# A change to a kernel

A Trainium2 kernel in raw Bass. Each change is traced through the code before it is run; then its result is given, and at the end why.

## The inputs

From the reference program:

~~~python
D_MODEL = 1024
BATCH = 1
SEQ = 256
DEPTH = 2
MEM_LEN = 256
MLA_HEADS = 8
MLA_NOPE_DIM = 64
MLA_ROPE_DIM = 32
MLA_V_DIM = 64
Q_LORA_RANK = 384
KV_LORA_RANK = 256
ROPE_THETA = 10000.0
DIL_HEADS = 8
DIL_HEAD_DIM = 64
DIL_PATTERNS = ((128, 1), (512, 4), (2048, 16))
N_BUCKETS = 32
MAX_DISTANCE = 2048
X_HEADS = 4
X_HEAD_DIM = D_MODEL // X_HEADS
D_FF = 4 * D_MODEL
Q_BLOCK = 128
EPS = 1e-6
MLA_WIDTH = MLA_HEADS * MLA_V_DIM
DIL_WIDTH = DIL_HEADS * DIL_HEAD_DIM
MIX_WIDTH = MLA_WIDTH + DIL_WIDTH
MLA_QK_DIM = MLA_NOPE_DIM + MLA_ROPE_DIM
IN_WIDTH = Q_LORA_RANK + KV_LORA_RANK + MLA_ROPE_DIM + 3 * DIL_WIDTH
DEPTH_2 = 1
D_MIX = D_MODEL
HEAD_DIM = 64
SG_WIDTH = D_MIX // 2
SG_GROUPS = SG_WIDTH // HEAD_DIM
SG_CHUNK = 128
NSA_WIDTH = D_MIX - SG_WIDTH
NSA_HEADS = NSA_WIDTH // HEAD_DIM
NSA_KV_HEADS = 2
NSA_GROUP = NSA_HEADS // NSA_KV_HEADS
KV_WIDTH = NSA_KV_HEADS * HEAD_DIM
N_BRANCH = 3
CMP_BLOCK = 32
CMP_STRIDE = 16
CMP_HIDDEN = 256
SLC_BLOCK = 64
def setup_inputs(seed=0):
    out = dict(first_inputs(seed))
    for name, value in second_inputs(seed + 1).items():
        if name != "x":
            out[name + "_2"] = value
    return out
def setup_inputs(seed=0):
    import zlib
    import numpy as np
    out = dict(_drawn_inputs(seed))
    spreads = {}
    factors = {'norm_mix_g_2': 2.695,
     'sg_ln_g_2': 8.0,
     'sg_ln_b_2': 8.0,
     'sg_b_2': 2.82,
     'q_norm_g_2': 8.0,
     'k_norm_g_2': 8.0,
     'cmp_b1_2': 8.0,
     'cmp_b2_2': 8.0,
     'mix_out_g_2': 3.217,
     'norm_mem_g_2': 8.0,
     'mem_kv_norm_g_2': 8.0,
     'mem_q_norm_g_2': 8.0,
     'mem_k_norm_g_2': 8.0,
     'norm_ffn_g_2': 7.173}
    for name, (base, spread) in spreads.items():
        noise = np.random.default_rng([zlib.crc32(name.encode()), seed]).standard_normal(out[name].shape)
        drawn = base * np.exp(spread * noise) if base else spread * noise
        out[name] = __import__('jax').numpy.asarray(drawn.astype(out[name].dtype))
    for name, factor in factors.items():
        out[name] = (out[name] * factor).astype(out[name].dtype)
    return out
~~~

## The kernel

This version passes the check below. Parts that the changes do not touch are left out, as marked.

~~~python
from contextlib import ExitStack
import numpy as np
import concourse.bass as bass
from concourse import mybir
F32 = mybir.dt.float32
F32R = mybir.dt.float32r
I32 = mybir.dt.int32
ALU = mybir.AluOpType
ACT = mybir.ActivationFunctionType
AX = mybir.AxisListType
P = 128
T = 256
TI = T // P
D = 1024
KD = D // P
# ... lines 16 to 24 left out
HEADS = 8
# ... lines 26 to 29 left out
G_PRE_MIX, G_POST_MIX, G_MEM, G_PRE_X, G_POST_X, G_PRE_MLP, G_POST_MLP, G_Q, G_KV = (
# ... lines 31 to 76 left out
N_MIX, N_MEM, N_KV, N_FFN, N_B1, N_MQ, N_MK, N_SGB, N_Q, N_K, N_B2, N_POS, N_ROWS = (
    0, 8, 16, 24, 32, 36, 37, 38, 46, 47, 50, 52, 84)
N_CMP = 15
GELU_A, GELU_B = 0.044715, (2 / np.pi) ** 0.5
PER = {
    "slab_used": 64, "stat_mm": 7, "kpe_mm": 1, "scores": 16, "p_turned": 16, "pv": 16, "o_turned": 8,
    "first_bank": 5,
    "sumsq": 12,
    "slab_hi": 64, "act_hi": 32, "eps_sq": 3, "square": 24, "root": 7, "c_square": 1, "c_hi": 5, "kpe": 1,
    "v_evac": 6, "probs": 16, "pt_a": 8, "xkv_evac": 8, "o_hi": 8, "a_evac": 12, "h_sq": 16,
    "slab_lo": 64, "act_lo": 32, "rstd": 4, "back_inv": 3, "x_back": 8, "both_roots": 1, "gains": 1, "g_next": 1, "rope_k": 1, "z_evac": 20, "c_norm": 2,
    "c_lo": 5, "biased": 12, "neg_max": 16, "pt_v": 8, "o_evac": 8, "rinv": 8, "o_lo": 8,
    "x_part": 24, "x_new": 24, "up_scaled": 16, "h_lo": 16,
}
# ... lines 91 to 102 stand in the diff
     ("pv", 12), ("pv", 13), ("turn", 14), ("turn", 15), ("ot", 4), ("ot", 5), ("pv", 14), ("pv", 15),
# ... lines 104 to 110 stand in the diff
          ("mem", 2): ("mem2", 2), ("ot", 2): ("ot2", 10), ("slab", 19): ("w0", 2), ("hs", 6): ("hs6", 6),
          ("scores", 12): ("scores12", 14), ("ot", 4): ("ot4", 2), ("slab", 25): ("mo0", 2)}
TE_ORDER_2 = (
    [("pair", 0), ("stat", 0), ("slab", 2), ("slab", 3), ("slab", 4), ("hs", 0), ("sgw", 0), ("sgw", 1),
     ("slab", 5), ("slab", 6), ("hs", 1), ("hs", 2), ("slab", 7), ("cht", 0), ("slab", 8), ("slab", 9), ("cht", 1),
     ("slab", 10), ("hs", 3)]
    + [("scores", u) for u in range(4)] + [("slab", 11), ("slab", 12), ("turn", 0), ("scores", 4), ("turn", 1),
     ("pv", 0), ("scores", 5), ("turn", 2), ("pv", 1), ("slab", 13), ("turn", 3), ("pv", 2), ("turn", 4), ("pv", 3),
     ("slab", 14), ("turn", 5), ("pv", 4), ("pv", 5)]
    + [("vturn", 0), ("cscores", 0), ("cscores", 1)] + [("mem", b) for b in range(4)]
    + [("scores", u) for u in range(6, 10)] + [("slab", 15), ("sgu", 0), ("sgu", 1), ("slab", 16), ("hs", 4), ("hs", 5),
     ("cturn", 0), ("cpv", 0), ("cpv", 1), ("turn", 6), ("scores", 10), ("turn", 7), ("pv", 6), ("scores", 11),
     ("turn", 8), ("pv", 7), ("slab", 17), ("turn", 9), ("pv", 8), ("turn", 10), ("pv", 9), ("turn", 11), ("pv", 10),
     ("pv", 11), ("slab", 18)] + [("ot", b) for b in range(4)]
    + [("slab", s) for s in range(19, 23)] + [("pair", 23), ("stat", 1), ("hs", 6), ("hs", 7)]
    + [("scores", u) for u in range(12, 16)] + [("turn", 12), ("turn", 13), ("pv", 12), ("turn", 14), ("pv", 13),
     ("turn", 15), ("pv", 14), ("pv", 15)] + [("ot", 4), ("ot", 5)]
    + [("slab", 25), ("slab", 26), ("pair", 27), ("stat", 2)] + [("slab", s) for s in range(29, 51)]
    + [("out", 0)] + [("slab", s) for s in range(51, 55)] + [("out", 1)] + [("slab", s) for s in range(55, 59)]
# ... lines 130 to 157 left out
def bank_uses_2():
    uses = []
    for kind, n in TE_ORDER_2:
        if kind == "slab":
            uses += slab_banks_2(n)
        elif kind == "pair":
            uses += slab_banks_2(n) + slab_banks_2(n + 1)
        elif kind == "scores":
            uses.append((f"scores{n}", "biased" if n < 12 else "probs", n + 1))
        elif kind == "turn":
            uses.append((f"turn{n}", *pt_signal(n)))
        elif kind == "pv":
# ... lines 170 to 176 left out
        else:
            signal = {"stat": "root", "sgw": "sgw_evac", "hs": "hs_root", "vturn": "vblk", "cht": "ch_evac",
                      "cscores": "c_biased", "sgu": "sgu_evac", "cturn": "cturn_evac", "ot": "o_lo", "out": "out_evac"}[kind]
# ... lines 180 to 195 left out
def slab_banks(s):
# ... lines 197 to 200 left out
    if s < 9:
        return [(f"z{s}", "v_evac", 2 * (s - 6))]
    if s < 11:
        return [(f"uq{b}", "z_evac", 9 + b) for b in (2 * (s - 9), 2 * (s - 9) + 1)]
    if s == 11:
        return [("uk0", "z_evac", 14), ("uk1", "z_evac", 16), ("uv0", "v_evac", 5), ("uv1", "v_evac", 6)]
# ... lines 207 to 214 left out
def bank_uses():
    uses = []
    for kind, n in TE_ORDER:
        if kind in ("slab", "half"):
# ... lines 219 to 221 left out
        elif kind == "pair":
# ... lines 223 to 225 left out
        elif kind == "kpe":
            uses.append(("kpe", "kpe", 1))
        elif kind == "scores":
            uses.append((f"scores{n}", "biased", n + 1) if n < 12 else (f"scores{n}", "probs", n + 1))
        elif kind == "turn":
            uses.append((f"turn{n}", *pt_signal(n)))
        elif kind == "ot":
            uses.append((f"ot{n}", "o_lo", n + 1))
# ... lines 234 to 252 left out
def build(nc, A, out):
    ctx = ExitStack()
    with ctx:
        def sem(name):
            return ctx.enter_context(nc.semaphore(name))
        def sb(name, shape, dt=F32, on=ctx):
            return on.enter_context(nc.sbuf_tensor(name, shape, dt))
# ... lines 260 to 268 left out
        toep = sb("toep", [P, HEADS, T])
# ... lines 270 to 280 left out
        rstd = sb("rstd", [P, T + TI])
# ... lines 282 to 289 left out
        with early:
# ... lines 291 to 293 left out
            v_dil = sb("v_dil", [P, TI, 512], on=early)
            o_tok = sb("o_tok", [P, TI, 512], on=early)
            o_hi = sb("o_hi", [P, KD, T], F32R, on=early)
# ... lines 297 to 305 left out
        sig = {name: sem(name) for name in PER}
        raw_loaded = [sem(f"raw_loaded{r}") for r in range(RAW)]
        i_load = {n: sem("i_" + n) for n in ("cst", "x", "mem", "gains", "pos", "relb", "rows", "skew", "toep", "gains_2",
# ... lines 309 to 322 left out
        def value(name, layer, n):
            return layer * PER[name] + (n + (PER[name] if name in CREDIT else 0))
# ... lines 325 to 416 left out
        def split_hi(act, layer, s):
            loads = s // RAW + 1 + (second(layer) and s >= 3)
            act.wait_ge(raw_loaded[s % RAW], layer * (16 * 32) + 16 * loads)
            if 64 * layer + s >= RING:
                act.wait_ge(sig["slab_used"], value("slab_used", layer, s - RING + 1))
            pieces = split_views_2 if second(layer) else split_views
            views = pieces(s if s < 64 else 0, w_hi[:, slot(layer, s)], raw[:, s % RAW])
            for n, (d, r) in enumerate(views):
                ins = act.activation(d, r, ACT.Copy)
            ins.then_inc(sig["slab_hi"], 1)
        def split_lo(dve, layer, s):
            dve.wait_ge(sig["slab_hi"], value("slab_hi", layer, s + 1))
            sp = s if s < 64 else 0
            pieces = split_views_2 if second(layer) else split_views
            for (d, r), (h, _) in zip(pieces(sp, w_lo[:, slot(layer, s)], raw[:, s % RAW]),
                                      pieces(sp, w_hi[:, slot(layer, s)], raw[:, s % RAW])):
                ins = dve.tensor_tensor(d, r, h.bitcast(F32), ALU.subtract)
            ins.then_inc(sig["slab_lo"], 1)
# ... lines 435 to 441 left out
        def bank(use, layer=0):
            return banks[(INDEX_2 if second(layer) else INDEX)[use] % N_BANKS]
# ... lines 444 to 464 left out
        def columns_slab(pe, layer, s, o, src_hi, src_lo, ready=None, first=True, last=True):
# ... lines 466 to 474 left out
            ins.then_inc(sig["slab_used"], 1)
        def slab_pair(pe, layer, s, names, ready):
# ... lines 477 to 506 left out
            ins.then_inc(sig["slab_used"], 2)
        def half_slab(pe, layer, s, o, src_hi, src_lo, half):
# ... lines 509 to 517 left out
            if half:
                ins.then_inc(sig["slab_used"], 1)
        def rows_slab(pe, layer, s, o, src_hi, src_lo):
# ... lines 521 to 527 left out
            ins.then_inc(sig["slab_used"], 1)
# ... lines 529 to 544 left out
        latents = vx[:, :, :].rearrange("p i n -> p (i n)").rearrange("p (k t) -> p k t", t=T)
# ... lines 546 to 579 left out
        def _(sp):
            for name in CREDIT:
                sp.sem_inc(sig[name], PER[name])
            sp.dma_start(ident, A["shape_constants"][:, C_IDENT:C_IDENT + P]).then_inc(i_load["ident"], 16)
            sp.dma_start(q_t[:, :, :].rearrange("p a b -> p (a b)").rearrange("p (i n) -> p i n", i=TI),
                         A["x"][0].rearrange("(i p) n -> p i n", p=P)).then_inc(i_load["x"], 16)
            sp.dma_start(k_t[:, :, :].rearrange("p a b -> p (a b)").rearrange("p (i n) -> p i n", i=TI),
                         A["mem"][0].rearrange("(i p) n -> p i n", p=P)).then_inc(i_load["mem"], 16)
# ... lines 588 to 614 left out
        def _(pool):
# ... lines 616 to 631 left out
            pool.dma_start(vx[:, 0, 0:T].bitcast(I32), bass.AP(A["positions"].tensor, 0, [[0, P], [1, T]]))\
                .then_inc(i_load["pos"], 16)
            pool.dma_start(v_mla[0:8, 1, P:3 * P].rearrange("r (l c) -> r l c", l=DEPTH),
                           A["pre_mix_g"].rearrange("l (r c) -> r l c", c=P)).then_inc(i_load["first_gain"], 16)
            pool.dma_start(small[0:32, 0:8], A["rel_bias"]).then_inc(i_load["relb"], 16)
            for name, row in (("pre_mix_g", G_PRE_MIX), ("post_mix_g", G_POST_MIX), ("mem_g", G_MEM),
# ... lines 638 to 641 left out
                pool.dma_start(v_mla[row:row + n, 0, 0:2 * P].rearrange("r (l c) -> r l c", l=DEPTH),
                               A[name].rearrange("l (r c) -> r l c", c=P)).then_inc(i_load["gains"], 16)
            add_squares(0, 0)
            pool.wait_ge(i_evac, 7)
            pool.dma_start(toep_rows, qk_dil[0:HEADS, 0:2, :].rearrange("h a b -> h (a b)"))\
                .then_inc(i_load["rows"], 16)
            pool.wait_ge(i_load["rows"], 16)
            pool.dma_start(toep_skew, bass.AP(toep_rows.tensor, 0, [[512, HEADS], [0, P], [1, 512]]))\
                .then_inc(i_load["skew"], 16)
            pool.wait_ge(i_load["skew"], 16)
            pool.dma_start(toep[:, :, :], bass.AP(toep_skew.tensor, P - 1, [[511, P], [P * 512, HEADS], [1, T]]))\
                .then_inc(i_load["toep"], 16)
# ... lines 654 to 664 left out
            pool.wait_ge(sig["slab_used"], value("slab_used", DEPTH - 1, 64))
# ... lines 666 to 685 left out
        def _(act):
            act.dma_start(cst[:, P:C_END], A["shape_constants"][:, P:C_END]).then_inc(i_load["cst"], 16)
            act.wait_ge(i_clear, 4)
            for row, src in gain_rows_2(A):
# ... lines 690 to 694 left out
                act.dma_start(dst, src).then_inc(i_load["gains_2"], 16)
            act.wait_ge(i_load["mem"], 16)
# ... lines 697 to 699 left out
            act.wait_ge(i_load["cst"], 16)
            act.wait_ge(i_stat, TI)
            act.activation(root[:, 0:TI], row_sum[:, 0:TI], ACT.Sqrt, scale=1.0 / D, bias=eps)\
                .then_inc(i_stat, 1)
            def scaled_hi(layer, first, src, dst, gain, n=8, src_ready=None, square=None, gains=g_cur, k0=0, k1=None):
                for k in range(k0, n if k1 is None else k1):
                    if src_ready is not None:
                        src_ready(k)
                    name = "act_hi" if n == 8 else "c_hi"
                    act.activation(dst[:, k], src[:, k], ACT.Copy, scale=gains[:, gain + k:gain + k + 1])\
                        .then_inc(sig[name], 1)
                    if square is not None and k % 2:
                        if gains is g_cur or gains is g_next:
                            act.activation(qk_dil[:, k - 1:k + 1, :], src[:, k - 1:k + 1], ACT.Square)\
                                .then_inc(sig["square"], 1)
                        else:
                            squares(layer, square, k // 2, src[:, k - 1:k + 1])
                    if square in (2, 4, 6) and (gains is g_cur or gains is g_next) and k == 2:
                        act.activation(eps_tile, branch_root, ACT.Square, scale=(8 * EPS) ** 0.5)\
                            .then_inc(sig["eps_sq"], 1)
# ... lines 720 to 724 left out
            def root_of(layer, stat, use, width, d=D):
                act.wait_ge(sig["stat_mm"], value("stat_mm", layer, stat + 1))
                act.activation(root[:, 0:width], bank(use, layer)[:, 0:width], ACT.Sqrt, scale=1.0 / d, bias=eps)\
                    .then_inc(sig["root"], 1)
            def branch_root_of(layer, stat):
                act.wait_ge(sig["stat_mm"], value("stat_mm", layer, stat + 1))
                act.activation(branch_root, bank(f"stat{stat}", layer)[:, 0:T], ACT.Sqrt, scale=1.0 / D, bias=eps)\
                    .then_inc(sig["root"], 1)
            def x_root_of(layer, stat, use, width):
                act.wait_ge(sig["stat_mm"], value("stat_mm", layer, stat + 1))
                act.activation(root[:, 0:width], bank(use, layer)[:, 0:width], ACT.Sqrt, scale=1.0 / D)\
                    .then_inc(sig["root"], 1)
            def load_table(func):
                act.activation(small[:, 12:13], eps, func)
            def branch_out(layer, norm, first_slab, first, per_bank=1):
                name = {2: "mix", 4: "xo", 6: "down"}[norm]
                pos = {2: 1, 4: 3, 6: 5}[norm]
                for b in range(4):
# ... lines 743 to 746 left out
                    act.wait_ge(sig["slab_used"], value("slab_used", layer, s + per_bank))
                    squares(layer, pos, b, halves(bank(f"{name}{b}")[:, :]))
                    act.activation(qk_dil[:, 2 * b:2 * b + 2, :], halves(bank(f"{name}{b}")[:, :]), ACT.Copy)\
                        .then_inc(sig["a_evac"], 1)
            def exps(layer, u, heads, keys, col, src=None, step=1):
# ... lines 752 to 755 left out
                for h in range(heads):
                    r = w[:, h, :] if src is None else src[:, h, :]
                    c = slice(col + step * h, col + step * h + 1)
                    ins = act.activation(w[:, h, :], r, ACT.Exp, bias=neg_max[:, c], accum_out=row_sum[:, c])
                ins.then_inc(sig["probs"], 1)
            def causal_exps(layer, u):
                i, heads, kt = (unit_2 if second(layer) else unit)(u % 6)
                exps(layer, u, len(heads), P * kt, 16 * (u // 6) + 8 * i + heads[0], step=heads.step)
# ... lines 764 to 770 left out
            def turned_out(layer, u):
                act.wait_ge(sig["p_turned"], value("p_turned", layer, u + 1))
                if u >= PT_RING:
                    act.wait_ge(sig["pv"], value("pv", layer, u - PT_RING + 1))
                act.activation(p_t[:, u % PT_RING, :], bank(f"turn{u}", layer)[:, :], ACT.Copy)\
                    .then_inc(sig["pt_a"], 1)
            def o_part(layer, b, tile0, i):
                act.wait_ge(sig["o_turned"], value("o_turned", layer, b + 1))
                act.activation(o_hi[:, tile0:tile0 + 4, P * i:P * i + P],
                               bank(f"ot{b}", layer)[:, :].rearrange("p (a t) -> p a t", a=4), ACT.Copy)\
                    .then_inc(sig["o_hi"], 1)
            act.wait_ge(i_evac, 5)
            scaled_hi(0, 0, x_t, act_hi, 0, square=0, gains=g_pre[:, 0, :])
            split_hi(act, 0, 0)
            split_hi(act, 0, 1)
            for b in range(4):
                act.wait_ge(i_turned, 6 + b)
                act.activation(mem_t[:, 2 * b:2 * b + 2, :], halves(banks[4 + b][:, :]), ACT.Copy)\
# ... lines 789 to 794 left out
            for layer in range(DEPTH):
                act.wait_ge(sig["gains"], value("gains", layer, 1))
                split_hi(act, layer, 3)
                (x_root_of if layer else root_of)(layer, 0, "stat0", T + TI)
                split_hi(act, layer, 4)
                split_hi(act, layer, 5)
                split_hi(act, layer, 6)
                act.wait_ge(sig["z_evac"], value("z_evac", layer, 4))
                act.activation(kx_t[:, 0:5, :], latents[:, 0:5, :], ACT.Square).then_inc(sig["c_square"], 1)
                act.wait_ge(sig["stat_mm"], value("stat_mm", layer, 2))
                if layer:
                    act.wait_ge(sig["back_inv"], value("back_inv", layer - 1, 3))
                act.activation(root[:, 0:T], bank("stat1")[:, 0:T], ACT.Sqrt, scale=1.0 / Q_RANK, bias=eps)
                act.activation(root[:, T:2 * T], bank("stat1")[:, T:2 * T], ACT.Sqrt, scale=1.0 / KV_RANK,
# ... lines 809 to 861 stand in the diff
                        o_part(layer, 3, 0, 1)
# ... lines 863 to 871 stand in the diff
                          src_ready=lambda k: act.wait_ge(sig["x_new"], value("x_new", layer, k + 1)))
                split_hi(act, layer, 26)
                split_hi(act, layer, 27)
                x_root_of(layer, 3, "stat3", T)
                load_table(ACT.Exp)
                split_hi(act, layer, 28)
                split_hi(act, layer, 29)
                for u in range(12, 16):
                    exps(layer, u, 2, T, 32 + 2 * (u - 12), halves(bank(f"scores{u}")[:, :]))
                    if u == 13:
                        split_hi(act, layer, 30)
                        turned_out(layer, 13)
                load_table(ACT.Sqrt)
                o_part(layer, 4, 0, 0)
                turned_out(layer, 15)
                o_part(layer, 5, 0, 1)
                o_part(layer, 6, 4, 0)
                o_part(layer, 7, 4, 1)
                branch_out(layer, 4, 28, 4)
                branch_root_of(layer, 4)
                scaled_hi(layer, 24, x_t, act_hi, G_PRE_MLP, square=4,
# ... lines 893 to 901 left out
                scaled_hi(layer, 32, x_t, act_hi, 0, square=6, gains=g_next,
# ... lines 903 to 909 left out
            def head_root(n, width, scale, bias):
                act.wait_ge(once["hs_mm"], n + 1)
                act.activation(head_sq[:, n % 2, 0:width], bank(f"hs{n}", DEPTH)[:, 0:width], ACT.Sqrt,
                               scale=scale, bias=bias).then_inc(once["hs_root"], 1)
            def hidden_tanh(kind):
                c = slice(60 * kind, 60 * kind + 60)
                act.wait_ge(once["ch_poly"], kind + 1)
                act.activation(ch_y[:, c], ch_z[:, c], ACT.Tanh, scale=GELU_B).then_inc(once["ch_tanh"], 1)
                act.wait_ge(once["ch_g"], kind + 1)
                act.activation(ch_hi[:, c], ch_z[:, c], ACT.Copy, scale=0.5).then_inc(once["ch_hi"], 1)
            def gelu_in(b):
                dst = (v_dil if b < 2 else vx)[:, :, 256 * (b % 2):256 * (b % 2) + 256]
                act.wait_ge(sig["slab_used"], v2("slab_used", 12 + b))
                for i in range(TI):
                    ins = act.activation(dst[:, i], bank(f"g{b}", DEPTH)[:, T * i:T * i + T], ACT.Copy,
                                         scale=rstd[:, T + i:T + i + 1])
# ... lines 926 to 930 left out
            def gelu_tanh(b):
                act.wait_ge(once["g_poly"], b + 1)
                act.activation(gelu_part[b % 2], gelu_part[b % 2], ACT.Tanh, scale=GELU_B)\
# ... lines 934 to 940 left out
            def ab_root(n):
                act.wait_ge(once["ab_var"], 2 * n + 2)
                c = slice(2 * n, 2 * n + 2)
                act.activation(ab_stat[:, c], ab_stat[:, c], ACT.Sqrt, scale=1.0 / 512, bias=eps)\
# ... lines 945 to 955 left out
            act.activation(mem_stat[:, 0:2], mem_stat[:, 0:2], ACT.Sqrt, scale=1.0 / D, bias=eps)\
                .then_inc(once["mem_root"], 1)
            act.wait_ge(once["cin"], 1)
            act.activation(cin_hi, cin, ACT.Copy).then_inc(once["cin_hi"], 1)
# ... lines 960 to 965 left out
            for n in range(2):
                act.wait_ge(once["sgw_turned"], n + 1)
                act.activation(sg_w[:, 4 * n:4 * n + 4], bank(f"sgw{n}", DEPTH)[:, :].rearrange(
                    "p (g t) -> p g t", g=4), ACT.Copy).then_inc(once["sgw_evac"], 1)
# ... lines 970 to 980 left out
            causal_exps(DEPTH, 0)
            causal_exps(DEPTH, 1)
            act.wait_ge(sig["slab_used"], v2("slab_used", 10))
            act.wait_ge(once["neg_rstd"], 1)
            for i in range(TI):
                ins = act.activation(gates[:, i], bank("gates", DEPTH)[:, 24 * i:24 * i + 24].rearrange(
                    "p (h b) -> p h b", b=3), ACT.Exp, scale=neg_rstd[:, i:i + 1])
            ins.then_inc(once["gate_exp"], 1)
            split_hi(act, DEPTH, 13)
            causal_exps(DEPTH, 2)
            causal_exps(DEPTH, 3)
            split_hi(act, DEPTH, 14)
            gelu_in(0)
            causal_exps(DEPTH, 4)
            turned_out(DEPTH, 1)
            split_hi(act, DEPTH, 15)
            gelu_in(1)
            causal_exps(DEPTH, 5)
            gelu_tanh(0)
            turned_out(DEPTH, 3)
            gelu_tanh(1)
            split_hi(act, DEPTH, 16)
            turned_out(DEPTH, 5)
# ... lines 1004 to 1015 left out
            for v in range(2):
                act.wait_ge(once["c_ready"], v + 1)
                act.activation(c_p[:, v], c_p[:, v], ACT.Exp).then_inc(once["c_exp"], 1)
            act.wait_ge(sig["slab_used"], v2("slab_used", 15))
            for k in range(8):
                act.wait_ge(once["mem_turned"], k // 2 + 1)
                act.activation(act_hi[:, k], bank(f"mem{k // 2}", DEPTH)[:, T * (k % 2):T * (k % 2) + T], ACT.Copy,
                               scale=g_2[:, N_KV + k:N_KV + k + 1]).then_inc(sig["act_hi"], 1)
# ... lines 1024 to 1038 left out
            for n in range(2):
                act.wait_ge(sig["slab_used"], v2("slab_used", 18 + n))
# ... lines 1041 to 1096 left out
        def _(dve):
# ... lines 1098 to 1102 left out
            dve.wait_ge(i_load["cst"], 16)
            dve.wait_ge(i_load["pos"], 16)
# ... lines 1105 to 1135 left out
            def inverse_root(layer, stat, dst, src):
                n = stat + 1 if second(layer) else {0: 1, 1: 2, 3: 3, 5: 4}[stat]
                dve.wait_ge(sig["root"], value("root", layer, stat + 1))
                dve.reciprocal(dst, src).then_inc(sig["rstd"], 1)
                dve.wait_ge(sig["rstd"], value("rstd", layer, n))
# ... lines 1141 to 1146 left out
            def scaled(layer, use, dst, scale, slab=None, cols=None):
                if slab is not None:
                    dve.wait_ge(sig["slab_used"], value("slab_used", layer, slab + 1))
# ... lines 1150 to 1152 left out
            def bias_and_max(layer, u):
                i, heads, kt = (unit_2 if second(layer) else unit)(u % 6)
                n, w, step = len(heads), P * kt, heads.step
                dve.wait_ge(sig["scores"], value("scores", layer, u + 1))
                if u >= P_RING:
                    dve.wait_ge(sig["p_turned"], value("p_turned", layer, u - P_RING + 1))
                dst = probs[:, u % P_RING, :].rearrange("p (h k) -> p h k", k=w)
                if u < 6 and not second(layer):
                    table = toep[:, heads[0]:heads[0] + step * (n - 1) + 1:step, T - w:T]
                else:
                    table = causal[:, T - w:T].unsqueeze(1).broadcast_to([P, n, w])
                dve.tensor_tensor(dst, bank(f"scores{u}", layer)[:, :].rearrange("p (h k) -> p h k", k=w), table,
                                  ALU.add).then_inc(sig["biased"], 1)
                dve.wait_ge(sig["biased"], value("biased", layer, u + 1))
                c = 16 * (u // 6) + 8 * i + heads[0]
                dve.tensor_reduce(neg_max[:, c:c + step * (n - 1) + 1:step], dst, AX.X, ALU.max, negate=True)\
                    .then_inc(sig["neg_max"], 1)
            def turned_out(layer, u):
                dve.wait_ge(sig["p_turned"], value("p_turned", layer, u + 1))
                if u >= PT_RING:
                    dve.wait_ge(sig["pv"], value("pv", layer, u - PT_RING + 1))
                dve.tensor_copy(p_t[:, u % PT_RING, :], bank(f"turn{u}", layer)[:, :]).then_inc(sig["pt_v"], 1)
            def o_out(layer, b, u, col, n):
                dve.wait_ge(sig["probs"], value("probs", layer, u + 1))
                dve.reciprocal(row_inv[:, col:col + n], row_sum[:, col:col + n]).then_inc(sig["rinv"], 1)
                dve.wait_ge(sig["rinv"], value("rinv", layer, b + 1))
                dve.wait_ge(sig["pv"], value("pv", layer, u + 1))
                if b >= TI:
                    dve.wait_ge(sig["o_turned"], value("o_turned", layer, b - TI + 1))
                w = 512 // n
                dve.tensor_tensor(o_tok[:, b % TI, :].rearrange("p (h d) -> p h d", h=n),
                                  bank(f"o{b}", layer)[:, :].rearrange("p (h d) -> p h d", h=n),
                                  row_inv[:, col:col + n].unsqueeze(2).broadcast_to([P, n, w]), ALU.mult)\
                    .then_inc(sig["o_evac"], 1)
            def o_rest(layer, b, tile0, i):
                dve.wait_ge(sig["o_hi"], value("o_hi", layer, b + 1))
                t = slice(P * i, P * i + P)
                dve.tensor_tensor(o_lo[:, tile0:tile0 + 4, t], bank(f"ot{b}", layer)[:, :].rearrange(
                    "p (a t) -> p a t", a=4), o_hi[:, tile0:tile0 + 4, t].bitcast(F32), ALU.subtract)\
# ... lines 1192 to 1217 left out
            def rescaled(layer, norm):
                dve.wait_ge(sig["square"], value("square", layer, 8 * norm + 12))
                for j in range(4):
                    pair = x_t[:, 2 * j:2 * j + 2, :]
                    dve.tensor_tensor(pair, pair, twice(back_scale), ALU.mult).then_inc(sig["x_back"], 1)
                dve.wait_ge(sig["x_back"], value("x_back", layer, 4 * norm + 4))
            def hidden_up(layer, used, split):
                for b in range(17):
                    if b < 16:
                        dve.wait_ge(sig["slab_used"], value("slab_used", layer, used + b))
                        if b >= P_RING:
                            dve.wait_ge(sig["h_sq"], value("h_sq", layer, b - P_RING + 1))
                        dve.scalar_tensor_tensor(halves(probs[:, b % P_RING, :]), halves(bank(f"up{b}", layer)[:, :]),
                                                 0.0, twice(rstd[:, 0:T]), ALU.max, ALU.mult)\
# ... lines 1232 to 1255 left out
            for layer in range(DEPTH):
# ... lines 1257 to 1259 left out
                inverse_root(layer, 0, rstd[:, :], root[:, 0:T + TI])
                dve.tensor_tensor(rope_k[:, :], rope[:, :], rstd[:, 0:T], ALU.mult).then_inc(sig["rope_k"], 1)
                scaled(layer, "z0", latents[:, 0:2, :], 1.0, 0)
                scaled(layer, "z1", latents[:, 2:4, :], 1.0, 1)
                split_lo(dve, layer, 4)
                dve.wait_ge(i_load["rows"], 16)
                scaled(layer, "z2", qk_dil[:, 0:2, :], DIL_SCALE, 2)
                split_lo(dve, layer, 5)
                dve.wait_ge(sig["slab_used"], value("slab_used", layer, 4))
                dve.tensor_tensor(latents[:, 4, :], bank("z3")[:, 0:T], rstd[:, 0:T], ALU.mult)\
                    .then_inc(sig["z_evac"], 1)
                dve.wait_ge(sig["rope_k"], value("rope_k", layer, 1))
                dve.tensor_tensor(latents[:, 5, :], bank("z3")[:, T:2 * T], rope_k[:, :], ALU.mult)\
                    .then_inc(sig["z_evac"], 1)
                split_lo(dve, layer, 6)
                scaled(layer, "z4", qk_dil[:, 2:4, :], DIL_SCALE, 4)
                if layer:
                    dve.wait_ge(sig["z_evac"], value("z_evac", layer, 5))
                    back_inverse(layer - 1, 2)
                split_lo(dve, layer, 7)
                scaled(layer, "z5", qk_dil[:, 4:6, :], 1.0, 5)
                split_lo(dve, layer, 8)
                scaled(layer, "z6", qk_dil[:, 6:8, :], 1.0, 6)
                inverse_root(layer, 1, rstd_c[:, :, :], halves(root[:, 0:2 * T]))
                for n, (a, b) in enumerate(((0, 3), (3, 5))):
# ... lines 1285 to 1295 stand in the diff
                    else:
# ... lines 1297 to 1309 stand in the diff
                o_out(layer, 0, 1, 0, 8)
                for k in range(4):
                    rest(layer, "act_lo", 8 + k + 1, mem_t, G_MEM, act_hi, act_lo)
                query_bank(2)
                query_bank(3)
                turned_out(layer, 4)
                for k in range(4, 8):
                    rest(layer, "act_lo", 8 + k + 1, mem_t, G_MEM, act_hi, act_lo)
                for b in range(2):
                    dve.wait_ge(sig["first_bank"], value("first_bank", layer, 3 + b))
                    for half in range(2):
# ... lines 1321 to 1349 stand in the diff
                split_lo(dve, layer, 22)
                for s in range(23, 26):
                    split_lo(dve, layer, s)
                residual(layer, 2, 0, 0, G_POST_MIX, 16, G_PRE_X)
                split_lo(dve, layer, 26)
                split_lo(dve, layer, 27)
                inverse_root(layer, 3, rstd[:, 0:T], root[:, 0:T])
                def x_query(b):
                    scaled(layer, f"xq{b}", q_t[:, 2 * b:2 * b + 2, :], X_SCALE, 24 + b)
                def x_max(u):
                    dve.wait_ge(sig["scores"], value("scores", layer, u + 1))
                    c = 32 + 2 * (u - 12)
                    dve.tensor_reduce(neg_max[:, c:c + 2], halves(bank(f"scores{u}")[:, :]), AX.X, ALU.max,
                                      negate=True).then_inc(sig["neg_max"], 1)
# ... lines 1364 to 1371 left out
                turned_out(layer, 12)
                x_max(14)
                x_max(15)
                o_out(layer, 4, 12, 32, 2)
                o_out(layer, 5, 13, 34, 2)
                turned_out(layer, 14)
# ... lines 1378 to 1380 left out
                o_out(layer, 6, 14, 36, 2)
                o_out(layer, 7, 15, 38, 2)
# ... lines 1383 to 1390 left out
                inverse_root(layer, 5, rstd[:, 0:T], root[:, 0:T])
# ... lines 1392 to 1416 left out
            def key_value(n):
                dve.wait_ge(sig["slab_used"], v2("slab_used", n + 2))
                b = bank(f"y{n + 1}", DEPTH)
                dve.tensor_tensor(k_t[:, n, :], b[:, 0:T], rstd[:, 0:T], ALU.mult)
                dve.tensor_tensor(v_mla[:, :, P * n:P * n + P], b[:, T:2 * T].rearrange("p (i c) -> p i c", i=TI),
                                  rstd[:, T:T + TI].unsqueeze(2).broadcast_to([P, TI, P]), ALU.mult)\
                    .then_inc(once["y_evac"], 1)
            def queries(n):
                dve.wait_ge(sig["slab_used"], v2("slab_used", n + 4))
                dve.tensor_tensor(q_t[:, 2 * n:2 * n + 2, :], halves(bank(f"y{n + 3}", DEPTH)[:, :]),
                                  twice(rstd[:, 0:T]), ALU.mult).then_inc(once["y_evac"], 1)
            def hidden_rows(kind):
                dve.wait_ge(sig["slab_used"], v2("slab_used", 7 + 2 * kind))
# ... lines 1430 to 1447 left out
            def gelu_poly(b):
                part = gelu_part[b % 2]
                x = (v_dil if b < 2 else vx)[:, :, 256 * (b % 2):256 * (b % 2) + 256]
# ... lines 1451 to 1453 left out
            def gelu_out(b):
                x = (v_dil if b < 2 else vx)[:, :, 256 * (b % 2):256 * (b % 2) + 256]
# ... lines 1456 to 1463 left out
            def attention_out(b):
# ... lines 1465 to 1471 left out
                dve.wait_ge(sig["pv"], v2("pv", u + 1))
# ... lines 1473 to 1475 left out
            def update(b, after, n, done, count):
                pair = x_t[:, 2 * b:2 * b + 2, :]
                if n == 0:
                    dve.tensor_tensor(pair, pair, twice(down_inverse), ALU.mult).then_inc(sig["x_back"], 1)
                    dve.wait_ge(sig["x_back"], v2("x_back", b + 1))
                dve.wait_ge(sig[done], v2(done, count))
                dve.tensor_tensor(pair, halves(bank(after + str(b), DEPTH)[:, :]), pair, ALU.add)\
# ... lines 1483 to 1489 left out
            dve.tensor_scalar(neg_rstd, rstd[:, T:T + TI], -1.0, None, ALU.mult).then_inc(once["neg_rstd"], 1)
            dve.wait_ge(sig["slab_used"], v2("slab_used", 1))
# ... lines 1492 to 1535 left out
            dve.wait_ge(sig["slab_used"], v2("slab_used", 11))
# ... lines 1537 to 1624 left out
            def memory_keys(n):
                dve.wait_ge(sig["slab_used"], v2("slab_used", 16 + n))
# ... lines 1627 to 1650 left out
            def memory_key_norms(n):
                pair = kx_t[:, 2 * n:2 * n + 2, :]
# ... lines 1653 to 1681 left out
            for n in range(2):
                dve.wait_ge(sig["slab_used"], v2("slab_used", 24 + n))
                dve.tensor_tensor(q_t[:, 2 * n:2 * n + 2, :], halves(bank(f"mq{n}", DEPTH)[:, :]),
                                  twice(rstd[:, 0:T]), ALU.mult).then_inc(once["mq_evac"], 1)
            for n in range(2):
                pair = q_t[:, 2 * n:2 * n + 2, :]
                head_norms(6 + n, [(pair, pair, N_MQ, 0, 512)], 512)
            for u in range(12, 16):
                dve.wait_ge(sig["scores"], v2("scores", u + 1))
# ... lines 1691 to 1720 left out
        def _(pe):
# ... lines 1722 to 1728 left out
            pe.wait_ge(i_load["ident"], 16)
            pe.wait_ge(i_load["x"], 16)
            turn_rows(prologue_x, 0)
            pe.wait_ge(i_load["first_gain"], 16)
# ... lines 1733 to 1739 left out
            pe.wait_ge(i_load["gains"], 16 * 9)
# ... lines 1741 to 1743 left out
            pe.wait_ge(i_load["relb"], 16)
            pe.wait_ge(i_load["cst"], 16)
            pe.matmul(banks[1][0:HEADS, :], small[0:33, 0:HEADS], cst[0:33, C_ONEHOT:C_ONEHOT + 512],
                      start=True, stop=True).then_inc(i_turned, 1)
            pe.wait_ge(i_load["gains_2"], 16 * len(gain_rows_2(A)))
# ... lines 1749 to 1798 left out
            def scores(layer, u):
                b = open_bank(pe, layer, f"scores{u}")
                if u < 12:
# ... lines 1802 to 1804 left out
                    if u == 6:
                        pe.wait_ge(sig["z_evac"], value("z_evac", layer, 16))
                        pe.wait_ge(sig["kpe"], value("kpe", layer, 1))
# ... lines 1808 to 1823 left out
                ins.then_inc(sig["scores"], 1)
            def turn(layer, u):
# ... lines 1826 to 1830 left out
            def pv(layer, u):
# ... lines 1832 to 1836 left out
                if u < 12:
                    i, heads, kt = unit(u % 6)
                    if u in (0, 6):
                        pe.wait_ge(sig["v_evac"], value("v_evac", layer, 4 if u == 0 else 6))
# ... lines 1841 to 1851 left out
                ins.then_inc(sig["pv"], 1)
# ... lines 1853 to 1858 left out
            def slab(layer, s):
                names = [u for u, _, _ in slab_banks(s)]
                if s in (9, 10):
# ... lines 1862 to 1874 left out
                    ins.then_inc(sig["slab_used"], 1)
                elif s == 11:
# ... lines 1877 to 1890 left out
                    for i in range(TI):
# ... lines 1892 to 1896 left out
                        ins.then_inc(sig["first_bank"] if i == 0 else sig["slab_used"], 1)
                elif s in (7, 8) or 16 <= s < 20:
                    rows_slab(pe, layer, s, open_bank(pe, layer, names[0]), act_hi, act_lo)
                elif s < 48:
# ... lines 1901 to 1908 left out
                    columns_slab(pe, layer, s, b, *((o_hi, o_lo) if from_o else (act_hi, act_lo)), ready=wait)
# ... lines 1910 to 1915 left out
            def down_slab(layer, s, b, c):
# ... lines 1917 to 1927 left out
                ins.then_inc(sig["slab_used"], 1)
# ... lines 1929 to 1932 left out
            def kpe(layer, _):
                b = open_bank(pe, layer, "kpe")
                pe.wait_ge(sig["z_evac"], value("z_evac", layer, 5))
                pe.matmul(b[:, 0:T], sel, latents[:, 5, :], start=True, stop=True).then_inc(sig["kpe_mm"], 1)
            def pair(layer, s):
# ... lines 1938 to 2021 left out
            def scores_2(u):
# ... lines 2023 to 2038 left out
                ins.then_inc(sig["scores"], 1)
            def pv_2(u):
# ... lines 2041 to 2059 left out
                ins.then_inc(sig["pv"], 1)
# ... lines 2061 to 2079 left out
            def slab_2(s):
                names = [u for u, _, _ in slab_banks_2(s)]
                act_parts, o_parts = (act_hi, act_lo), (o_hi, o_lo)
                if s == 2:
# ... lines 2084 to 2094 left out
                    ins.then_inc(sig["slab_used"], 1)
                elif 5 <= s < 9:
# ... lines 2097 to 2105 left out
                    ins.then_inc(sig["slab_used"], 1)
                elif s == 10:
# ... lines 2108 to 2117 left out
                    ins.then_inc(sig["slab_used"], 1)
                elif s == 9:
# ... lines 2120 to 2128 left out
                    ins.then_inc(sig["slab_used"], 1)
                elif 11 <= s < 15 or 17 <= s < 19:
                    rows_slab(pe, DEPTH, s, open_bank(pe, DEPTH, names[0]), *act_parts)
                elif s in (25, 26):
# ... lines 2133 to 2135 left out
                    for m in range(4):
# ... lines 2137 to 2142 left out
                        if m % 2:
                            ins.then_inc(sig["first_bank" if m == 1 else "slab_used"], 1)
# ... lines 2145 to 2184 left out
~~~

## The check

Each version is built for the chip and then run in the instruction-level simulator with its race detector on. The run must end, and the outputs must be finite and agree with the reference within bounds. A version can fail by a data race, a semaphore race, a deadlock, NaN or inf, wrong values, a read of memory that it has not written, or a refusal by the build. The simulator fills memory that was never written with NaN and refuses most reads of bytes that still belong to an earlier tile. The race detector takes semaphore waits and drains, with what follows from them, as order. Queue order serves between TensorE's matmuls and transposes, except in the row-tile case below; on another engine it does not order a compute instruction's write after an earlier compute instruction's read, whatever the distance. It also counts as data races, when nothing orders them, two engines on one PSUM bank and 32-partition quadrant, reads included; two matmuls from different row tiles of one tiling mode into one bank and quadrant; and two Pool instructions in which different Q7 cores both read or both write the same 16 partitions, the cores being counted from each operand's start partition. A wait on an engine's compute instruction covers its earlier compute instructions. Most reads of SBUF or PSUM bytes last written under another tensor's name are refused, padding included.

## Change 1, to the kernel above

~~~diff
--- before.py
+++ after.py
@@ -91,12 +91,12 @@
 CREDIT = ["slab_lo", "root", "a_evac", "up_scaled", "x_new"]
 TE_ORDER = (
     [("pair", 0), ("stat", 0), ("slab", 2), ("slab", 3), ("slab", 4), ("slab", 5), ("stat", 1),
-     ("slab", 6), ("kpe", 0), ("slab", 7)] + [("scores", u) for u in range(4)] + [("slab", 8), ("slab", 9),
-     ("turn", 0), ("scores", 4), ("turn", 1), ("pv", 0), ("scores", 5), ("turn", 2), ("pv", 1), ("slab", 10),
-     ("turn", 3), ("pv", 2), ("turn", 4), ("pv", 3), ("slab", 11), ("turn", 5), ("pv", 4), ("pv", 5)]
-    + [("scores", u) for u in range(6, 10)] + [("slab", 12), ("ot", 0), ("ot", 1), ("slab", 13), ("slab", 14),
-     ("slab", 15), ("turn", 6), ("scores", 10), ("turn", 7), ("pv", 6), ("scores", 11), ("turn", 8), ("pv", 7),
-     ("slab", 16), ("turn", 9), ("pv", 8), ("turn", 10), ("pv", 9), ("slab", 17), ("turn", 11), ("pv", 10),
+     ("slab", 6), ("kpe", 0), ("slab", 7)] + [("scores", u) for u in range(4)] + [("slab", 8), ("turn", 0), ("turn", 1),
+     ("slab", 9), ("scores", 4), ("pv", 0), ("scores", 5), ("pv", 1), ("turn", 2), ("turn", 3), ("slab", 10),
+     ("pv", 2), ("pv", 3), ("turn", 4), ("turn", 5), ("slab", 11), ("pv", 4), ("pv", 5), ("scores", 6), ("slab", 12)]
+    + [("scores", u) for u in range(7, 10)] + [("ot", 0), ("ot", 1), ("slab", 13), ("slab", 14),
+     ("turn", 6), ("scores", 10), ("turn", 7), ("slab", 15), ("pv", 6), ("pv", 7), ("scores", 11), ("turn", 8),
+     ("turn", 9), ("slab", 16), ("pv", 8), ("pv", 9), ("turn", 10), ("turn", 11), ("slab", 17), ("pv", 10),
      ("pv", 11), ("slab", 18), ("ot", 2), ("ot", 3), ("slab", 19)]
     + [("slab", s) for s in range(20, 24)] + [("stat", 2), ("pair", 24), ("stat", 3), ("slab", 26),
      ("scores", 12), ("scores", 13), ("slab", 27), ("turn", 12), ("turn", 13), ("scores", 14), ("scores", 15),
@@ -104,7 +104,7 @@
      ("half", 28), ("ot", 6), ("ot", 7), ("half", 29), ("rest", 28), ("rest", 29), ("slab", 30), ("slab", 31),
      ("stat", 4), ("pair", 32), ("stat", 5)]
     + [("slab", s) for s in range(34, 64)] + [("stat", 6)])
-WARM = {("pair", 0): ("z0", 4), ("turn", 0): ("turn0", 1), ("pv", 0): ("o0", 1), ("pv", 7): ("xv0", 2), ("pair", 24): ("xq0", 3),
+WARM = {("pair", 0): ("z0", 4), ("pair", 24): ("xq0", 3),
         ("pair", 32): ("up0", 3), }
 WARM_2 = {("pair", 0): ("y0", 4), ("hs", 1): ("hs1", 2), ("cht", 0): ("cht0", 3), ("slab", 9): ("gates", 10), ("slab", 10): ("kc", 4),
           ("hs", 3): ("hs3", 3), ("slab", 11): ("g0", 2), ("pv", 1): ("g2", 3), ("scores", 8): ("scores8", 6),
@@ -809,53 +809,63 @@
                                bias=eps).then_inc(sig["root"], 1)
                 split_hi(act, layer, 7)
                 split_hi(act, layer, 8)
-                act.wait_ge(sig["c_norm"], value("c_norm", layer, 2))
-                scaled_hi(layer, 0, latents, o_hi, G_Q, n=5)
+                load_table(ACT.Exp)
                 act.wait_ge(sig["kpe_mm"], value("kpe_mm", layer, 1))
                 act.activation(k_t[64:P, :, :], bank("kpe")[64:P, 0:T].unsqueeze(1).broadcast_to([64, HEADS, T]),
                                ACT.Copy).then_inc(sig["kpe"], 1)
                 split_hi(act, layer, 9)
-                for u in range(4):
-                    causal_exps(layer, u)
-                    if u in (1, 2):
-                        b = u - 1
-                        act.wait_ge(sig["slab_used"], value("slab_used", layer, 8 + b))
-                        for t in range(TI):
-                            act.activation(v_dil[:, t, T * b:T * b + T], bank(f"z{7 + b}")[:, T * t:T * t + T],
-                                           ACT.Copy, scale=rstd[:, T + t:T + t + 1]).then_inc(sig["v_evac"], 1)
-                        split_hi(act, layer, 10 + b)
+                def values_out(b):
+                    act.wait_ge(sig["slab_used"], value("slab_used", layer, 8 + b))
+                    for t in range(TI):
+                        act.activation(v_dil[:, t, T * b:T * b + T], bank(f"z{7 + b}")[:, T * t:T * t + T],
+                                       ACT.Copy, scale=rstd[:, T + t:T + t + 1]).then_inc(sig["v_evac"], 1)
+                values_out(0)
+                act.wait_ge(sig["c_norm"], value("c_norm", layer, 2))
+                scaled_hi(layer, 0, latents, o_hi, G_Q, n=5)
+                causal_exps(layer, 0)
+                causal_exps(layer, 1)
+                split_hi(act, layer, 10)
+                values_out(1)
                 turned_out(layer, 1)
+                causal_exps(layer, 2)
+                causal_exps(layer, 3)
+                split_hi(act, layer, 11)
                 causal_exps(layer, 4)
+                turned_out(layer, 3)
                 causal_exps(layer, 5)
-                act.wait_ge(sig["slab_used"], value("slab_used", layer, 9))
                 scaled_hi(layer, 8, mem_t, act_hi, G_MEM, k1=4)
-                turned_out(layer, 3)
+                split_hi(act, layer, 12)
                 scaled_hi(layer, 8, mem_t, act_hi, G_MEM, k0=4)
-                split_hi(act, layer, 12)
+                turned_out(layer, 5)
                 split_hi(act, layer, 13)
-                turned_out(layer, 5)
                 for t in range(TI):
                     if t == 0:
                         act.wait_ge(sig["first_bank"], value("first_bank", layer, 5))
                     act.activation(v_mla[:, t, :], bank(f"uv{t}")[:, :], ACT.Copy).then_inc(sig["v_evac"], 1)
-                split_hi(act, layer, 14)
-                for b in range(4):
-                    causal_exps(layer, 6 + b)
-                    if b == 1:
-                        o_part(layer, 0, 4, 0)
-                        o_part(layer, 1, 4, 1)
-                    if b == 0:
-                        split_hi(act, layer, 15)
+                def memory_keys_out(b):
                     act.wait_ge(sig["slab_used"], value("slab_used", layer, 13 + b))
                     act.activation(kx_t[:, 2 * b:2 * b + 2, :], halves(bank(f"xk{b}")[:, :]), ACT.Copy)\
                         .then_inc(sig["xkv_evac"], 1)
-                    if b in (1, 2):
-                        split_hi(act, layer, 15 + b)
+                causal_exps(layer, 6)
+                split_hi(act, layer, 14)
+                memory_keys_out(0)
+                causal_exps(layer, 7)
+                o_part(layer, 0, 4, 0)
+                o_part(layer, 1, 4, 1)
+                split_hi(act, layer, 15)
+                causal_exps(layer, 8)
+                causal_exps(layer, 9)
+                memory_keys_out(1)
+                split_hi(act, layer, 16)
+                memory_keys_out(2)
+                split_hi(act, layer, 17)
+                turned_out(layer, 7)
                 causal_exps(layer, 10)
-                turned_out(layer, 7)
+                memory_keys_out(3)
+                split_hi(act, layer, 18)
+                turned_out(layer, 9)
                 causal_exps(layer, 11)
                 load_table(ACT.Sqrt)
-                split_hi(act, layer, 18)
                 for b in range(4):
                     if b == 3:
                         o_part(layer, 2, 0, 0)
@@ -863,9 +873,9 @@
                     act.wait_ge(sig["slab_used"], value("slab_used", layer, 17 + b))
                     act.activation(vx[:, :, T * b:T * b + T], halves(bank(f"xv{b}")[:, :]), ACT.Copy)\
                         .then_inc(sig["xkv_evac"], 1)
-                    if b < 2:
-                        turned_out(layer, 9 + 2 * b)
                     split_hi(act, layer, 19 + b)
+                    if b == 0:
+                        turned_out(layer, 11)
                 branch_out(layer, 2, 20, 0)
                 branch_root_of(layer, 2)
                 scaled_hi(layer, 16, x_t, act_hi, G_PRE_X, square=2,
@@ -1285,11 +1295,17 @@
                     dve.tensor_tensor(latents[:, a:b, :], latents[:, a:b, :],
                                       rstd_c[:, n, :].unsqueeze(1).broadcast_to([P, b - a, T]), ALU.mult)\
                         .then_inc(sig["c_norm"], 1)
+                dve.wait_ge(i_load["toep"], 16)
+                bias_and_max(layer, 0)
+                bias_and_max(layer, 1)
+                split_lo(dve, layer, 9)
                 dve.wait_ge(sig["c_norm"], value("c_norm", layer, 2))
                 for k in range(5):
                     rest(layer, "c_lo", k + 1, latents, G_Q, o_hi, o_lo)
-                split_lo(dve, layer, 9)
-                dve.wait_ge(i_load["toep"], 16)
+                bias_and_max(layer, 2)
+                turned_out(layer, 0)
+                bias_and_max(layer, 3)
+                split_lo(dve, layer, 10)
                 def query_bank(b):
                     if b % 2 == 0:
                         dve.wait_ge(sig["first_bank"], value("first_bank", layer, b // 2 + 1))
@@ -1297,13 +1313,9 @@
                         dve.wait_ge(sig["slab_used"], value("slab_used", layer, 10 + b // 2))
                     dve.tensor_tensor(q_t[:, 2 * b:2 * b + 2, :], halves(bank(f"uq{b}")[:, :]), twice(rope_q[:, :]),
                                       ALU.mult).then_inc(sig["z_evac"], 1)
-                for u in range(4):
-                    bias_and_max(layer, u)
-                turned_out(layer, 0)
-                split_lo(dve, layer, 10)
-                bias_and_max(layer, 4)
                 query_bank(0)
                 query_bank(1)
+                bias_and_max(layer, 4)
                 bias_and_max(layer, 5)
                 turned_out(layer, 2)
                 split_lo(dve, layer, 11)
@@ -1321,29 +1333,29 @@
                         src = halves(bank(f"uk{b}")[64 * half:64 * half + 64, :])
                         dst = k_t[0:64, 4 * b:4 * b + 4, :].rearrange("p (m a) t -> p m a t", a=2)[:, :, half, :]
                         dve.tensor_copy(dst, src).then_inc(sig["z_evac"], 1)
+                split_lo(dve, layer, 12)
                 o_out(layer, 1, 5, 8, 8)
-                split_lo(dve, layer, 12)
                 bias_and_max(layer, 6)
                 split_lo(dve, layer, 13)
                 bias_and_max(layer, 7)
                 bias_and_max(layer, 8)
                 split_lo(dve, layer, 14)
+                bias_and_max(layer, 9)
                 o_rest(layer, 0, 4, 0)
                 o_rest(layer, 1, 4, 1)
-                bias_and_max(layer, 9)
                 split_lo(dve, layer, 15)
                 split_lo(dve, layer, 16)
-                split_lo(dve, layer, 17)
                 turned_out(layer, 6)
                 bias_and_max(layer, 10)
+                split_lo(dve, layer, 17)
+                o_out(layer, 2, 7, 16, 8)
                 bias_and_max(layer, 11)
                 turned_out(layer, 8)
-                o_out(layer, 2, 7, 16, 8)
                 split_lo(dve, layer, 18)
                 turned_out(layer, 10)
                 split_lo(dve, layer, 19)
+                o_out(layer, 3, 11, 24, 8)
                 split_lo(dve, layer, 20)
-                o_out(layer, 3, 11, 24, 8)
                 split_lo(dve, layer, 21)
                 o_rest(layer, 2, 0, 0)
                 o_rest(layer, 3, 0, 1)
~~~

### Trace

1. Hunks in order.
- TE_ORDER: turns are paired, slabs 9, 10, 15, 16 and 17 move among turns and pvs, and slab 12 goes before scores 7 to 9, with `scores 6` still ahead of it.
- WARM: three warm entries go.
- ACT: `load_table(ACT.Exp)` is added (`small[:,12:13]`). The c_norm wait and `scaled_hi(... o_hi, G_Q, n=5)` go after `values_out(0)`. The exps, `turned_out`, `split_hi` and xk evacuations are reordered, and an explicit slab_used 9 wait is removed.
- ACT xv loop: only `turned_out(11)` remains there.
- DVE: the toep wait and biases 0 and 1 go before c_lo. `query_bank(0/1)` goes before bias 4. `o_out`, `o_rest` and `split_lo` are shuffled.

2. Are all signals still issued once and in count order? ACT turned_out: 1, 3, 5, 7, 9, 11. DVE: 0, 2, 4, 6, 8, 10. split_hi and split_lo run 9 to 22 ascending. v_evac: values_out(0) gives 1, 2; values_out(1) gives 3, 4; uv gives 5, 6, matching `("z8","v_evac",4)` and `("uv0","v_evac",5)`. z_evac: 8 before, query banks 9 to 12, uk 13 to 16. Slab order on PE is still ascending, so slab_used and first_bank counts hold.

3. PSUM banks. `banks[4 + b]` with b up to 3 suggests eight banks; N_BANKS is not printed, nor is the pv branch of the uses. With o0, o1, o2, o3 opened at pv 0, 2, 6, 8, the list is: z0 0, z1 1, stat0 2, z2..z5 3-6, stat1 7, z6 8, kpe 9, z7 10, s0..s3 11-14, z8 15, t0 16, t1 17, uq0 18, uq1 19, s4 20, o0 21, s5 22, t2 23, t3 24, uq2 25, uq3 26, o1 27, t4 28, t5 29, uk0 30, uk1 31, uv0 32, uv1 33, s6 34, xk0 35, s7 36, s8 37, s9 38, ot0 39, ot1 40, xk1 41, xk2 42, t6 43, s10 44, t7 45, xk3 46, o2 47, s11 48, t8 49, t9 50, xv0 51, o3 52, t10 53, t11 54, xv1 55, xv2 56, ot2 57, ot3 58, xv3 59. The number of uses is unchanged, so mix0 keeps index 60.

4. Deadlock at the first trips? uq0 (18) needs z7 gone, v_evac 2: `values_out(0)` runs before any exps and waits only for slab 7. uq1 needs biased 1. Slab 9 needs c_lo: c_hi follows values_out(0), and DVE reaches c_lo after biases 0 and 1 and split_lo 9, whose split_hi 9 is earlier on ACT. Turns 0 and 1 need probs 1 and 2, from exps after c_hi. o0 needs biased 3, s5 needs biased 4. DVE does bias 2, `turned_out(0)` (turn 0 precedes slab 9 on PE), then bias 3. No cycle.

5. Middle. t2 (23) needs v_evac 4, from values_out(1) before turned_out(1). uq3 needs z_evac 9. t5 (29) needs o0 evacuated: `o_out(layer, 0, 1, 0, 8)` waits pv 2, and pv 1 is ahead of turn 2. Could DVE be stuck before it? It needs turn 2 and split_hi 11, which ACT issues after exps 3. uv1 (33) needs z_evac 11 from query_bank(2), behind act_lo k<4; these need act_hi from ACT after exps 5 and turned_out(3), and turn 3 is ahead of slab 10. Closed.

6. Does `scores 6` ahead of slab 12 hang? It waits z_evac 16; the uk copies precede split_lo 12. Slab 12 then takes xk0 (35) after o1, o_evac 2, from `o_out(layer, 1, 5, 8, 8)`; its pv 5 precedes scores 6 and its pt_a 3 comes from turned_out(5), placed before the uv evacuation. It runs on.

7. Late part. t6 (43) needs xkv_evac 1, memory_keys_out(0). o2 (47) and s11 (48) need o_lo 1 and 2, both from o_rest before split_lo 15. t8 and t9 need xkv_evac 2 and 3, both before turned_out(7). ACT then waits turn 9 before exps 11: PE reaches it through scores 11 and turn 8 without probs 12. DVE `o_out(layer, 2, 7, 16, 8)` now precedes bias 11: it needs pv 7, and PE has pv 7 before scores 11, with turned_out(7) earlier on ACT. xv1 (55) needs o_evac 3. t11 (54) needs xkv_evac 4, memory_keys_out(3). pv 11 needs turned_out(11), after xv0's evacuation, which needs only slab 16. o_out(3) then waits pv 12, ahead of split_lo 20. split_hi 22 may need slab_lo 19 or 20, both reachable.

8. Rings. RING, RAW, P_RING and PT_RING are in left-out lines. Tightest use for PT_RING 2: turned_out(2) waits for pv 0, (3) for pv 1, both pvs before turn 2; the same holds for 4/5 (pv 2, 3), 8/9 (pv 6, 7) and 10/11 (pv 8, 9). P_RING 4: bias 9 waits p_turned 6, bias 10 waits 7, bias 11 waits 8; turns 5, 6 and 7 precede the matching points. Weight slots: split_hi 18 asks slab_used 19-RING with slab 15 already waited for, met at RING 3 or more; with RING 2 slab 16 is still reachable, as turn 9 needs only exps 9. Raw slots: split_hi s needs split_lo s-RAW, which DVE reaches each time (split_hi 17 needs 14 or 15).

9. The removed slab_used 9 wait: what keeps `scaled_hi(layer, 8, mem_t, act_hi...)` from overwriting act_hi while slab 8 reads it? `values_out(1)` waits `8 + b` = 9 earlier on the same queue. DVE's act_lo writes wait on act_hi 9, so inherit it.

10. values_out(0) now runs before any neg_max wait. Is rstd ordered? The preceding kpe_mm wait covers the kpe matmul, which waited z_evac 5; that DVE instruction follows the reciprocal whose rstd count DVE waited for. v_dil's older readers are last layer's pvs; v_dil scratch use in the left-out prologue is not visible.

11. The kpe copy into k_t[64:128] lost the c_norm wait. Layer 0's prologue mem in k_t was turned before ACT's `i_turned, 6 + b` waits. Layer 1's old readers, scores 11, are long covered. c_hi still follows c_norm 2, and c_lo waits c_norm too.

12. o_hi tile 4 is read by slab 11 and rewritten by o_part(0). That waits o_turned 1, and ot 0 follows slab 11; matmuls complete in program order by the Trainium skill's TensorE page. o_tok[:,0] is rewritten by o_out(2) behind o_turned 1.

13. toep: `dve.wait_ge(i_load["toep"], 16)` moved up before bias 0. Pool's chain waits only on i_evac and its own DMAs in the printed lines. ot banks: o_rest waits o_hi, so ACT and DVE do not read one bank together.

14. load_table(Exp) writes `small[:,12:13]`, which nobody printed reads. The Trainium skill's ScalarE page says Sqrt lies in another table set, but no Sqrt follows until `load_table(ACT.Sqrt)`. Removed WARM entries name no entry of the bank list.

15. Weighing: no cycle, miscount or lost order was found. The riskiest access is the earlier v_dil and act_hi writing, closed by kpe_mm with z_evac 5 and by values_out(1)'s slab_used 9 wait. Left over are hidden ring sizes and prologue scratch. A pass is forecast; a deadlock would be the likeliest miss.

Verdict before the run: it passes the check (chance of passing: 86 in 100).

### Result

The version failed with a data race.

~~~text
PsumBankConflict: PSUM bank conflict (core 0): Activation READ(bank1) and the earlier PE WRITE(bank1) both use PSUM bank 1, partitions 0-31, and nothing orders them: the earlier instruction is PE instruction #655 and engine Activation is only synchronized with PE instructions through #650.
Prior Instruction I-4843 :  PE Matmult out=[dt.float32@bank1_set:[[512, 128], [1, 512]]] in=[dt.float32r@w_lo_set+5632:[[6144, 128], [1, 512]], dt.float32r@o_hi_set+1152:[[2048, 128], [1, 128]]] start_tensor_calc=False stop_tensor_calc=False tile_size=(128, 128) tile_position=(0, 0) 
Current Instruction I-713 : ACT Activation out=[dt.float32@v_mla_set+512:[[1024, 128], [1, 512]]] in=[dt.float32@bank1_set:[[512, 128], [1, 512]], 0, 1, 0] func=ActivationFunctionType.Copy  update:S[v_evac]++1
~~~

## Trying a fix

The message sets the Activation read of `bank1`, I-713, against PE's write, I-4843, PE #655; Activation is synchronized only through PE #650. The read fills `v_mla_set+512`, so it is `uv1`, use 33 of the list, and 33 % 8 = 1. The write reads `o_hi_set+1152`: 4 * 256 + 128, tile 4, second token half.

Slab 11 signals `first_bank` after `uv0` and `slab_used` only after `uv1`. The evacuation waits for `first_bank` 5 at `t == 0`, nothing at `t == 1`. Formerly turn 5 followed slab 11, so `turned_out(layer, 5)` covered `uv1`. The change to `TE_ORDER` put turn 5 ahead of slab 11.

The `t == 1` read needs `slab_used` 12; waiting there keeps the new turn order and the early `uv0` copy. The query and key evacuations have their own waits.

~~~diff
--- before.py
+++ after.py
@@ -842,4 +842,6 @@
                     if t == 0:
                         act.wait_ge(sig["first_bank"], value("first_bank", layer, 5))
+                    else:
+                        act.wait_ge(sig["slab_used"], value("slab_used", layer, 12))
                     act.activation(v_mla[:, t, :], bank(f"uv{t}")[:, :], ACT.Copy).then_inc(sig["v_evac"], 1)
                 def memory_keys_out(b):
~~~

`slab_used` 12 is signalled by the last `uv1` matmul, so both reads of slab 11's value banks are ordered. Opening `uv1` needs `z_evac` 11, whose act_hi inputs Activation has already issued, so the wait should close no cycle. No count or allocation changes. The remaining risk is a later race that the first one hid, in the reordered memory slabs or in layer 1, or a ring size in left-out lines. Chance of passing: 85 in 100.

The patched version passed the check.

The run bears the cause out: with one wait added, the race is gone and no second fault appears, in layer 1 either; the patched version was not run on a chip. The patch cures the fault. The new turn order and the early `uv0` copy stay, and only a `uv1` copy that could have begun before its matmuls were done is given up. The printed lines show no other evacuation left without a wait.

## Why change 1 failed

The deciding rule stands in the check: two engines on one PSUM bank and 32-partition quadrant need an order, reads included.

A chip would be exposed too (not run). The Trainium skill's PSUM page says TensorE writing while ScalarE reads one bank and quadrant raises `PSUM_COLLISION` with wrong reads, and an early read could take an unfinished sum. Timing might hide it.

The trace in hindsight. No step asked which wait orders the uv1 copy after slab 11's second half. Step 6 came nearest: "pt_a 3 comes from turned_out(5), placed before the uv evacuation". It used that call only as the source of the signal that pv 5 needs and did not ask what its wait had been covering. Step 2 checked `v_evac` and `first_bank` counts, which show that signals balance but not that each read has a wait. Step 1's list of the slabs that move among turns and pvs leaves out slab 11, which turn 5 now precedes. Step 9 examined only the wait deleted in the diff, although moving a turn across a slab on PE removes an implied wait just as well.

The printed lines sufficed to raise the question: the `if t == 0` guard, the i == 0 / else increment, and the old and new orders of `("slab", 11)` and `("turn", 5)`. In the failing version no printed wait that names `slab_used` 12 stands before the loop on ACT (`split_hi(act, layer, 13)` waits in layer 0 for 14 - RING, with RING in a left-out line, which reaches 12 only at RING 2 or less), and `memory_keys_out(0)` with 13 comes after it.

Step 15's "No cycle, miscount or lost order was found" is therefore false in its last part. Step 3's indices for slab 11's banks hold; the fix's `33 % 8` takes N_BANKS, which is in a left-out line, as 8, and the reported `bank1` agrees. Step 14's "Removed WARM entries name no entry of the bank list" is false as well, since they name turn0, o0 and xv0, which are in that list; this has no part in the reported race.

To carry over. When a producer's issue order is changed, list every access that has no wait on its own producer, name the wait on a later instruction that had covered it, and check that this instruction still follows the producer or that another wait covers the access.
